# A change to a kernel

A Trainium2 kernel in raw Bass. Each change is traced through the code before it is run; then its result is given, and at the end why.

## The inputs

From the reference program:

~~~python
D_MODEL = 2048
BATCH = 1
SEQ = 256
DEPTH = 2
CHUNK = 64
N_MIXERS = 3
EPS = 1e-6
DA_HEAD_DIM = 128
DA_HEADS = D_MODEL // (2 * DA_HEAD_DIM)
DA_VALUE_DIM = 2 * DA_HEAD_DIM
Q_BLOCK = 128
S5_GROUP = 16
S5_GROUPS = D_MODEL // S5_GROUP
S5_STATE = 64
S5_DT_MIN = 0.001
S5_DT_MAX = 0.1
RET_QK_DIM = 256
RET_HEADS = D_MODEL // RET_QK_DIM
RET_V_DIM = 2 * RET_QK_DIM
ROPE_BASE = 10000.0
D_FF = 4 * D_MODEL
N_A = (DEPTH + N_MIXERS - 1) // N_MIXERS
N_B = (DEPTH + N_MIXERS - 2) // N_MIXERS
N_C = DEPTH // N_MIXERS
F32 = jnp.float32
DEPTH_2 = 1
FOX_HEAD_DIM = 128
FOX_WIDTH = D_MODEL // 2
FOX_HEADS = FOX_WIDTH // FOX_HEAD_DIM
RWKV_HEAD_DIM = 64
RWKV_WIDTH = D_MODEL // 2
RWKV_HEADS = RWKV_WIDTH // RWKV_HEAD_DIM
DECAY_LORA = max(32, int(round(D_MODEL ** 0.5 * 1.8 / 32)) * 32)
AAA_LORA = max(32, int(round(D_MODEL ** 0.5 * 1.8 / 32)) * 32)
RMS_EPS = 1e-6
GN_EPS = 64e-5
L2_EPS = 1e-12
FOX_COLS = sum(FOX_SIZES)
RWKV_COLS = sum(RWKV_SIZES)
def setup_inputs(seed=0):
    out = dict(first_inputs(seed))
    for name, value in second_inputs(seed + 1).items():
        if name != "x":
            out[name + "_2"] = value
    return out
def setup_inputs(seed=0):
    import zlib
    import numpy as np
    out = dict(_drawn_inputs(seed))
    spreads = {}
    factors = {'a_subln': 3.411,
     'b_a_re': 64.0,
     'b_a_im': 30.12,
     'b_log_dt': 36.576,
     'b_b_re': 41.192,
     'b_b_im': 44.288,
     'b_c_re': 42.984,
     'b_c_im': 45.912,
     'fox_forget_bias_2': 21.92,
     'rwkv_w2_2': 4.965,
     'rwkv_a0_2': 5.784,
     'rwkv_r_k_2': 3.746,
     'rwkv_ln_w_2': 4.389,
     'rwkv_ln_b_2': 8.0}
    for name, (base, spread) in spreads.items():
        noise = np.random.default_rng([zlib.crc32(name.encode()), seed]).standard_normal(out[name].shape)
        drawn = base * np.exp(spread * noise) if base else spread * noise
        out[name] = __import__('jax').numpy.asarray(drawn.astype(out[name].dtype))
    for name, factor in factors.items():
        out[name] = (out[name] * factor).astype(out[name].dtype)
    return out
~~~

## The kernel

This version passes the check below. Parts that the changes do not touch are left out, as marked.

~~~python
import math
from contextlib import ExitStack
import concourse.bass as bass
from concourse import mybir
F32 = mybir.dt.float32
F32R = mybir.dt.float32r
ALU = mybir.AluOpType
ACT = mybir.ActivationFunctionType
AX = mybir.AxisListType.X
P = 128
S = 256
MT = S // P
D = 2048
KT = D // P
NW = 512
# ... lines 16 to 21 left out
SPLIT = 4
# ... lines 23 to 27 left out
DA_HEADS = 8
# ... lines 29 to 35 left out
F_ITEMS = F_HEADS * MT
F_SCALE = F_HD ** -0.5
R_HD = 64
R_HEADS = H1 // R_HD
# ... lines 40 to 45 left out
TC = 64
# ... lines 47 to 79 left out
    def mark(self, sem, ins, *name):
        self.passed += 1
        assert self.value[name] == self.passed, (name, self.passed, self.value[name])
        ins.then_inc(sem, 1)
def da_groups():
# ... lines 85 to 92 left out
    names += [("o", DA_HEADS - 2 + e) for e in range(2)]
    return {name: n for n, name in enumerate(names)}
def da_steps():
    pe, act, dve = [], [], []
# ... lines 97 to 107 stand in the diff
            if n < 4:
                dve += ([("low", i)] if i % 2 else []) + [("mask", i), ("max", i), ("nmax", i)]
# ... lines 110 to 112 left out
def fox_steps():
# ... lines 114 to 116 left out
    for n in range(F_ITEMS + 3):
        sums, turns, probs, scores = n >= 3, 2 <= n <= F_ITEMS + 1, 1 <= n <= F_ITEMS, n < F_ITEMS
        pe += [("fv", n - 3)] * sums + [("ft", n - 2)] * turns + [("fs", n)] * scores
        act += [("fv", n - 3)] * sums + [("ft", n - 2)] * turns + [("fe", n)] * scores
        dve += [("fr", n - 1), ("fp", n - 1)] * probs
        dve += ([("fc", n)] * (n % 2) + [("fm", n), ("fx", n), ("fn", n)]) * scores
    act += [("sz", 0), ("sz", 1)]
    for m in range(MT):
        dve += [("oz", m), ("og", m)]
    return pe, act, dve
def rwkv_steps():
# ... lines 128 to 138 stand in the diff
             ("yb", m), ("yv", m), ("ob", m)] for m in range(MT)]
    ends[1] = [(name, 1) for name in ("mu", "nm", "yc", "y2", "vs", "sr", "yn", "yw", "ob")]
    early = {2: ends[0][0:2], 3: ends[0][2:3], 4: ends[0][3:4], 5: ends[0][4:5]}
    for m in range(MT):
# ... lines 143 to 145 left out
        dve += [(name, m, k) for k in range(2) for name in ("gi", "x0", "xi")] + [("xt", m, k) for k in range(2)]
# ... lines 147 to 183 left out
        self.chunk = 0
# ... lines 185 to 194 left out
def build(nc, I, out):
    with ExitStack() as ctx:
        def sb(name, shape, dt=F32):
            return ctx.enter_context(nc.sbuf_tensor(name, shape, dt))
        def sem(name):
            return ctx.enter_context(nc.semaphore(name))
# ... lines 201 to 205 left out
        def at(region, offset_kib, name, shape, dt=F32):
            base, size = regions[region]
            nbytes = 4 * math.prod(shape[1:])
            assert offset_kib * 1024 + nbytes <= size, (name, offset_kib, nbytes, size)
            return nc.alloc_sbuf_tensor_at(name, shape, dt, offset=base + int(offset_kib * 1024))
# ... lines 211 to 214 left out
        area("stg", 8)
        area("low", 2)
        area("gain", 8)
        stg = at("stg", 0, "stgs", [P, 2, MT, NW])
        gain = at("gain", 0, "gains", [P, D])
# ... lines 220 to 227 stand in the diff
        gain2 = at("mix", 16, "gain2", [P, D])
        qT = at("hid", 0, "qT", [P, KT, S])
        kT = at("hid", 16, "kT", [P, KT, S])
# ... lines 231 to 292 left out
        zb = at("hid", 24, "zb", [P, MT, H1])
# ... lines 294 to 296 left out
        sgH = [at("mix", 16 * m, f"sgH{m}", [P, H1], F32R) for m in range(MT)]
        sgL = [at("mix", 16 * m + 4, f"sgL{m}", [P, H1], F32R) for m in range(MT)]
        E1 = [at("mix", 16 * m, f"E1{m}", [P, H1]) for m in range(MT)]
        E2 = [at("mix", 16 * m + 4, f"E2{m}", [P, H1]) for m in range(MT)]
        sg = [at("mix", 16 * m + 8, f"sg{m}", [P, H1]) for m in range(MT)]
        sa = [at("mix", 16 * m + 12, f"sa{m}", [P, H1]) for m in range(MT)]
        zs = at("mix", 24, "zs", [P, MT, H1])
        kkh = [at("mix", 32, "kkh0", [P, H1]), at("hid", 0, "kkh1", [P, H1])]
        bt = [at("mix", 36, "bt0", [P, H1]), at("gain", 4, "bt1", [P, H1])]
        par = at("gain", 0, "par", [P, H1])
        tmp = at("gain", 4, "tmp", [P, H1])
        A4 = [at("xt", 8 + 16 * e, f"A4{e}", [P, 8, 4, TC]) for e in range(2)]
        XG = [at("stg", 4 * k, f"XG{k}", [P, 8, 2, TC]) for k in range(2)]
        QE = at("mix", 40, "QE", [P, R_HEADS, TC])
        QO = [at("hid", 4, "QO0", [P, R_HEADS, TC]), at("hid", 8, "QO1", [P, R_HEADS, TC])]
        AV = at("mix", 44, "AV", [P, R_HEADS, R_HD])
# ... lines 313 to 331 left out
        rsm = sb("rsm", [P, 10, R_HEADS])
# ... lines 333 to 338 left out
        decay = sb("decay", [P, 2, P])
# ... lines 340 to 352 left out
        RPE, RACT, RDVE = Steps(rpe_names), Steps(ract_names), Steps(rdve_names)
# ... lines 354 to 359 left out
        small = sb("small", [P, 256])
# ... lines 361 to 377 left out
        eps = small[:, 80:81]
# ... lines 379 to 384 left out
        acc = [[ctx.enter_context(nc.psum_tensor(f"acc{a}{m}", [P, NW], F32)) for m in range(MT)] for a in range(2)]
# ... lines 386 to 405 left out
        group_done = sem("group_done")
        group_high = sem("group_high")
        group_free = sem("group_free")
        low_term = sem("low_term")
        square_done = sem("square_done")
        hid_high = sem("hid_high")
        hid_low = sem("hid_low")
# ... lines 413 to 448 left out
        shift_out = sem("shift_out")
# ... lines 450 to 457 left out
        r_pe, r_act, r_dve = sem("r_pe"), sem("r_act"), sem("r_dve")
# ... lines 459 to 469 left out
        def _(sp):
# ... lines 471 to 506 left out
            def load_f(b):
                n = b % 3
                src = f_dram.rearrange("h p (q e) r s -> p h q (e r s)", e=2)[:, :, b]
                sp.dma_start(ft[:, n].rearrange("p (h e) r s -> p h (e r s)", h=2), src).then_inc(ft_in[n], 16)
            def s5_stream(c_last, last_load):
# ... lines 512 to 516 left out
                for b in range(2):
                    sp.wait_ge(phases_out[b], 16 * 4)
# ... lines 519 to 527 stand in the diff
                        sp.wait_ge(s_pe, SPE["g", k - 1])
                        load_g(k + 2)
                    if 4 <= k + 1 < S5_B:
                        sp.wait_ge(s_pool, SPOOL["zs", k - 3])
                        load_r(k + 1)
                    if 3 <= k:
                        sp.wait_ge(s_pe, SPE["y", k - 3])
                        load_f(k)
# ... lines 536 to 593 left out
        def _(pool):
# ... lines 595 to 598 left out
            nc.gpsimd.memset(eps, EPS).then_inc(const_a, 1)
# ... lines 600 to 658 left out
            def s5_tables():
# ... lines 660 to 677 left out
                wide = [P, S5_C // 4, S5_P]
# ... lines 679 to 735 left out
                for m in range(MT):
                    part = choose[:, m].rearrange("p (h a i) -> p h a i", h=2, a=MT)[:, :, m]
# ... lines 738 to 786 left out
            def s5_states():
                for b in range(S5_B):
# ... lines 789 to 794 left out
                    SPOOL.mark(s_pool, nc.gpsimd.tensor_tensor(zz[:, 1], blocks[:, 1:3], table(1), ALU.mult), "zs", b)
                    if b >= 2:
                        pool.wait_ge(s_pe, SPE["y", b - 2])
                    pool.wait_ge(s_pool, SPOOL["zs", b])
# ... lines 799 to 801 left out
            def previous_tokens():
                for n in range(8):
                    par = 1 - n % 2
                    pool.wait_ge(acc_free, 2 * (SECOND_FILL + 8 + n) + 6)
                    pool.wait_ge(shift_out, 2 * n + 1)
                    pool.dma_start(prev[1:P], stg[0:P - 1, par]).then_inc(prev_in, 16)
                    pool.dma_start(prev[0:1, 1], stg[P - 1:P, par, 0]).then_inc(prev_in, 16)
                    if n:
                        pool.dma_start(mixmu[:], I["rwkv_shift_mix_2"][:, n * NW:(n + 1) * NW].broadcast_to([P, NW])).then_inc(mixmu_in, 16)
            def delta_parameters():
# ... lines 812 to 814 left out
                for m in range(MT):
# ... lines 816 to 818 left out
                    if m == 0:
                        pool.wait_ge(shift_out, 17)
                        bcast("rwkv_k_k_2", par[:], r_par_in)
                for m in range(MT):
                    if m:
                        pool.wait_ge(r_dve, RDVE["kt", m - 1])
                        bcast("rwkv_k_k_2", par[:], r_par_in)
                    pool.wait_ge(r_dve, RDVE["kk0", m])
                    bcast("rwkv_k_a_2", par[:], r_par_in)
                    pool.wait_ge(r_dve, RDVE["ka", m])
# ... lines 829 to 851 left out
        def _(pe):
# ... lines 853 to 877 left out
            def hidden(c, fill, lead=False):
                for half in range(2):
                    pe.wait_ge(acc_free, (fill + half) * 2 + 2)
                    for i in range(HALF):
                        j = half * HALF + i
                        wide = [w[:, j % SPLIT].rearrange("p u (a n) -> p (u a) n", a=2) for w in (wH, wL)]
# ... lines 884 to 887 left out
                        pe.wait_ge(high_done, c * UNITS + (j + 1))
# ... lines 889 to 895 stand in the diff
                        pe.wait_ge(split_done, c * UNITS + (j + 1 + RAW))
                        for u in range(2 * UK):
                            k = 2 * UK * i + u
                            for m in range(MT):
                                last = nc.tensor.matmul(acc[half][m][:, 0:S], wide[1][:, u, m * P:(m + 1) * P], xH[:, k],
                                                        start=False, stop=k == KT - 1)
# ... lines 902 to 944 left out
            def mlp(after=None, tail=False):
                c0, f0, q0 = t.chunk, t.fill, t.square
                def block_of(b, lead=False, after=None, tail=False):
# ... lines 948 to 951 left out
                    for c in range(4):
                        product(b * 8 + (c0 + 4 + c), b * 12 + (f0 + 8 + c), c % 2, hH, hL,
                                mid=lead_mid(c - 1) if c and tail else None,
                                first=(lambda j: pe.wait_ge(hid_low, b * 8 + (q0 + j + 1))) if c == 0 else None)
# ... lines 956 to 993 left out
            def scores(i):
                h, qt = i // 2, i % 2
                nk = (qt + 1) * P
                if i % 4 == 0:
                    pe.wait_ge(group_free, g0 + DG["k", h // 2, 1] + 3)
                if i >= 2:
                    pe.wait_ge(d_dve, DDVE["mask", i - 2])
                for b in range(2):
                    last = nc.tensor.matmul(wk[i % 2][:, b, 0:nk], qT[:, 2 * h + b, qt * P:qt * P + P],
                                            kT[:, 2 * h + b, 0:nk], start=True, stop=True)
                DPE.mark(d_pe, last, "score", i)
# ... lines 1005 to 1012 left out
            def sums(i):
# ... lines 1014 to 1019 left out
                DPE.mark(d_pe, last, "sum", i)
            def turn_heads(j):
                for h in (2 * j, 2 * j + 1):
                    pe.wait_ge(d_dve, DDVE["norm", 2 * h + 1])
# ... lines 1024 to 1034 stand in the diff
                if kind < 2:
                    if w:
                        items(w - 1, 4 * kind + i)
                elif i < 2:
                    if w and i == 0:
                        pe.wait_ge(d_act, DACT["out", 4 * w - 1])
                    qk_turns(w, i)
                else:
                    if w and i == 2:
                        turn_heads(w - 1)
                    if w == 3:
                        items(3, i - 2)
# ... lines 1047 to 1276 left out
            def slot(p):
                n = p - 2
                if n < 0:
                    return
                if 3 <= n < F_ITEMS + 3:
                    fox_sums(n - 3)
                if 2 <= n < F_ITEMS + 2:
                    fox_turn(n - 2)
                if n < F_ITEMS:
                    fox_scores(n)
# ... lines 1287 to 1364 left out
            half = [slice(0, TC), slice(TC, P)]
# ... lines 1366 to 1487 left out
            pe.wait_ge(r_dve, RDVE["S", 1, 1])
# ... lines 1489 to 1493 left out
            for c in range(4):
                for j in range(UNITS):
                    par = j // HALF
                    if j % HALF == 0:
# ... lines 1498 to 1500 left out
                        elif par:
                            pe.wait_ge(r_dve, RDVE["ob", 1])
# ... lines 1503 to 1559 left out
        def _(act):
            t = Tally()
            def split(c, half, small=False, units=None):
                for j in units or range(half * HALF, half * HALF + HALF):
                    loads = j // RAW + 1
                    act.wait_ge(raw_in[j % RAW], c * (16 * UNITS // RAW) + (16 * loads * (2 if small else 1) + t.extra))
                    act.wait_ge(unit_used, c * UNITS + (j + 1))
                    n = LC if small else NW
                    nc.scalar.copy(wH[:, j % SPLIT, :, 0:n], raw[:, j % RAW, :, 0:n]).then_inc(high_done, 1)
# ... lines 1569 to 1581 left out
            def head_chunks(slot, evac, last):
                for k in range(12):
                    c = t.chunk + k
                    split(c, 1, units=(4, 5))
                    slot(k, 0)
                    split(c, 1, units=(6, 7))
                    slot(k, 1)
# ... lines 1589 to 1595 stand in the diff
                    last(i)
                    split(t.chunk, 1, units=(4 + i,))
                last(4)
            def slot_chunks(slot, evac):
                for k in range(8):
                    c = t.chunk + k
                    split(c, 1, units=(4, 5, 6))
                    slot(3 * k)
# ... lines 1604 to 1612 left out
            def high(n, nh, bank, dst):
                act.wait_ge(group_done, n + 1)
                nc.scalar.copy(dst, tp[bank][:]).then_inc(group_high, 1)
# ... lines 1616 to 1619 left out
            def norm(ready):
# ... lines 1621 to 1630 left out
                nc.scalar.activation(std, ss, ACT.Sqrt, bias=eps, scale=1.0 / D).then_inc(std_done, 1)
# ... lines 1632 to 1649 left out
            def lead_root():
                act.wait_ge(ssum_done, t.norm)
                nc.scalar.activation(std, ss, ACT.Sqrt, bias=eps, scale=1.0 / D).then_inc(std_done, 1)
# ... lines 1653 to 1658 left out
                lead_root()
            def mlp(after=None, ready=added, tail=False):
# ... lines 1661 to 1680 stand in the diff
                            added(c - 5)
                            lead_square(c - 5)
                            lead_high(c - 5)
# ... lines 1684 to 1690 stand in the diff
                block_of(0, after, entry=True)
                if after:
# ... lines 1693 to 1725 left out
            def qk_turned(w, kind):
                for g in range(2):
# ... lines 1728 to 1730 left out
                    nc.scalar.copy(dst[:, k:k + 2], tp[g][:]).then_inc(group_free, 1)
            def qkv_out(c):
# ... lines 1733 to 1736 left out
                for m in range(MT):
# ... lines 1738 to 1742 left out
                    nc.scalar.activation(dst, acc[c % 2][m][:], ACT.Copy, scale=rstd[:, m:m + 1]).then_inc(acc_free, 1)
            def exps(i):
                nk = (i % 2 + 1) * P
                act.wait_ge(d_dve, DDVE["nmax", i])
                for b in range(2):
                    e = ms[:, i % 2, b, 0:nk]
                    DACT.mark(d_act, nc.scalar.activation(e, e, ACT.Exp, bias=anm[:, i % 2, b:b + 1], scale=DA_HD ** -0.5,
                                                          accum_out=asum[:, i % 2, b:b + 1]), "exp", i, b)
            def turned_probs(i):
                act.wait_ge(group_done, g0 + DG["p", i] + 1)
                if i >= 2:
                    act.wait_ge(d_pe, DPE["sum", i - 2])
                nk = (i % 2 + 1) * P
                nc.scalar.copy(pT[:, i % 2].rearrange("p k q -> p (k q)")[:, 0:nk], tp[i % 2][:, 0, 0:nk]).then_inc(group_free, 1)
            def outs(i):
                h, qt = i // 2, i % 2
                act.wait_ge(d_pe, DPE["sum", i])
                o = oa[:, qt, h * DA_VD:(h + 1) * DA_VD]
                DACT.mark(d_act, nc.scalar.copy(o, tp[i % 2][:, 1]), "out", i)
                act.wait_ge(d_act, DACT["out", i])
                DACT.mark(d_act, nc.scalar.activation(osq[:], o, ACT.Square, accum_out=oss[:, i:i + 1]), "sq", i)
# ... lines 1764 to 1770 left out
            def items(j, n):
                if 3 <= n < 7:
                    outs(4 * j + n - 3)
                if 2 <= n < 6:
                    turned_probs(4 * j + n - 2)
                if n < 4:
                    exps(4 * j + n)
                if n == 7:
                    head_norm(j)
            def slot(c, i):
                w, kind = c // 3, c % 3
                if c == 0:
                    first_root(i)
                if kind < 2:
                    if w:
                        items(w - 1, 4 * kind + i)
                elif i < 2:
                    qk_turned(w, i)
                else:
                    if w and i == 2:
# ... lines 1791 to 1797 stand in the diff
            split(c0 + 1, 0)
            t.chunk += 4
# ... lines 1800 to 1833 left out
            nc.scalar.activation(std, ss, ACT.Sqrt, bias=eps, scale=1.0 / D).then_inc(std_done, 1)
            t.norm += 1
            act.wait_ge(rs_summed, 1)
            nc.scalar.copy(rs4, tp[0][:, 0, 0:S5_L]).then_inc(rs_in, 1)
# ... lines 1838 to 1880 left out
            for k in range(S5_B + 5):
# ... lines 1882 to 1892 left out
                if k >= 6 and k % 2 == 0:
                    j = (k - 6) // 2
                    act.wait_ge(group_done, n0 + j + 1)
                    nc.scalar.copy(hH[:, j:j + 9:8].rearrange("p k (n s) -> p k s n", s=S5_L),
                                   acc[1][1][:].rearrange("p (k s n) -> p k s n", k=2, s=S5_L)).then_inc(group_high, 1)
# ... lines 1898 to 1909 left out
            def gate(c):
# ... lines 1911 to 1915 left out
                for m in range(MT):
                    bank = acc[0][m][:] if c else tp[m][:].rearrange("p a s -> p (a s)")
                    nc.scalar.activation(stg[:, (c // 2) % 2, m], bank, ACT.Sigmoid).then_inc(acc_free, 1)
# ... lines 1919 to 1947 left out
            def second_turned(c):
                if c < 4:
                    for g in range(2):
# ... lines 1951 to 1953 left out
                        nc.scalar.copy(dst[:, k:k + 2], tp[g][:]).then_inc(group_free, 1)
# ... lines 1955 to 1958 left out
            def second_out(c):
# ... lines 1960 to 1962 left out
                for m in range(MT):
# ... lines 1964 to 1971 left out
                    if m == 0:
                        if 2 <= c < 4:
                            act.wait_ge(group_done, g0 + 2 * (c - 1))
                        if 11 <= c < 19:
                            act.wait_ge(shift_out, 2 * (c - 10) + 1)
# ... lines 1977 to 1980 left out
                    elif c > 16:
                        nc.scalar.activation(dst, src, ACT.Sigmoid, scale=r).then_inc(acc_free, 1)
                    else:
                        nc.scalar.activation(dst, src, ACT.Copy, scale=r).then_inc(acc_free, 1)
                if c > 16:
                    n = c - 17
                    act.wait_ge(acc_free, 2 * (f0 + 16 + n) + 6)
                    act.dma_start(gates[n // 4][:, :, (n % 4) * NW:(n % 4 + 1) * NW], stg[:, c % 2]).then_inc(gate_out[c % 2], 16)
# ... lines 1989 to 2004 left out
            def slot(p):
                n = p - 2
                if p == 0:
                    small_out()
                if 3 <= n < F_ITEMS + 3:
                    fox_out(n - 3)
                if 2 <= n < F_ITEMS + 2:
                    fox_turned(n - 2)
                if 0 <= n < F_ITEMS:
                    fox_exp(n)
                if n == F_ITEMS + 3:
                    for m in range(MT):
                        FACT.mark(f_act, nc.scalar.activation(fk[:, 4 * m:4 * m + 4].rearrange("p a s -> p (a s)"), fz[:, m],
                                                              ACT.Sigmoid), "sz", m)
# ... lines 2019 to 2021 left out
            B = [acc[0][0], acc[0][1], acc[1][0], acc[1][1]]
            B = [b[:] for b in B] + C
            halves = [slice(0, NW), slice(NW, H1)]
            def factor(name, dst, bank, m):
                nc.scalar.activation(dst[:, halves[0]], C[bank], ACT.Exp, scale=NEG_DECAY)
                RACT.mark(r_act, nc.scalar.activation(dst[:, halves[1]], C[bank + 1], ACT.Exp, scale=NEG_DECAY), name, m)
# ... lines 2028 to 2043 stand in the diff
                    nc.scalar.activation(sg[m][:, halves[0]], C[0], ACT.Sigmoid)
                    RACT.mark(r_act, nc.scalar.activation(sg[m][:, halves[1]], C[1], ACT.Sigmoid), "sigw", m)
                    act.wait_ge(r_act, RACT["sigw", m])
# ... lines 2047 to 2052 stand in the diff
                    RACT.mark(r_act, nc.scalar.activation(E1[m][:], E1[m][:], ACT.Exp, scale=NEG_DECAY), "E1", m)
# ... lines 2054 to 2060 stand in the diff
                    if s == 7:
                        act.wait_ge(r_dve, RDVE["bt", m])
                    for i in range(2 * s - 14, 2 * s - 10):
                        dst = (bkT if i < 4 else kkrT)[m][:, 4 * (i % 2):4 * (i % 2) + 4, (i // 2) % 2]
                        act.wait_ge(r_pe, RPE["T", m, i])
                        RACT.mark(r_act, nc.scalar.copy(dst, C[i % 4].rearrange("p (a t) -> p a t", a=4)), "T", m, i)
# ... lines 2067 to 2073 left out
            def end(m):
                act.wait_ge(r_dve, RDVE["vs", m])
# ... lines 2076 to 2104 left out
            def load_gates(c):
                if c == 1:
                    act.wait_ge(r_dve, RDVE["lz", 1])
# ... lines 2108 to 2139 left out
            for m in range(MT):
# ... lines 2141 to 2144 left out
                nc.scalar.activation(std[:, m:m + 1], ss[:, m:m + 1], ACT.Sqrt, bias=eps, scale=1.0 / D).then_inc(fin_std, 1)
# ... lines 2146 to 2151 left out
        def _(dve):
            t = Tally()
            def split(c, half, small=False, units=None):
                for j in units or range(half * HALF, half * HALF + HALF):
                    dve.wait_ge(high_done, c * UNITS + (j + 1))
                    n = LC if small else NW
                    nc.vector.tensor_tensor(wL[:, j % SPLIT, :, 0:n], raw[:, j % RAW, :, 0:n],
                                            wH[:, j % SPLIT, :, 0:n].bitcast(F32), ALU.subtract).then_inc(split_done, 1)
# ... lines 2160 to 2172 left out
            def head_chunks(slot, last):
                for k in range(12):
                    c = t.chunk + k
                    split(c, 1, units=(4, 5))
                    slot(k, 0)
                    split(c, 1, units=(6, 7))
                    slot(k, 1)
                    split(c + 1, 0, units=(0, 1))
                    slot(k, 2)
# ... lines 2182 to 2192 stand in the diff
                    c = t.chunk + k
                    split(c, 1, units=(4, 5, 6))
                    slot(3 * k)
                    split(c, 1, units=(7,))
                    split(c + 1, 0, units=(0, 1))
                    slot(3 * k + 1)
# ... lines 2199 to 2204 left out
            def low(nh, bank, dH, dL):
                dve.wait_ge(group_high, nh + 1)
                nc.vector.tensor_tensor(dL, tp[bank][:], dH.bitcast(F32), ALU.subtract).then_inc(group_free, 1)
            def low_of(g):
                low(t.high + g, g % 2, xH[:, 2 * g:2 * g + 2], xL[:, 2 * g:2 * g + 2])
# ... lines 2210 to 2241 left out
            def add_scaled(c, par, cols):
                done(c)
                for m in range(MT):
                    x = X[:, m, cols]
                    nc.vector.scalar_tensor_tensor(x, acc[par][m][:], rstd_sq[:, m:m + 1], x, ALU.mult, ALU.add).then_inc(acc_free, 1)
# ... lines 2247 to 2259 left out
            def add_to_x(c, par, cols):
                done(c)
                for m in range(MT):
                    nc.vector.tensor_tensor(X[:, m, cols], X[:, m, cols], acc[par][m][:], ALU.add).then_inc(acc_free, 1)
            def mlp(after=None, tail=None):
                lead_ends(1)
                nc.vector.tensor_tensor(rstd_sq, rstd, rstd, ALU.mult).then_inc(scale_own, 1)
                t.scale += 1
# ... lines 2268 to 2290 stand in the diff
                            lead_low(c - 5)
# ... lines 2292 to 2298 stand in the diff
                            if tail:
# ... lines 2300 to 2344 left out
            def first_root(i):
# ... lines 2346 to 2349 left out
                if i == 3:
                    dve.wait_ge(lam_exp, 1)
                    nc.vector.tensor_tensor(nlam, lame[:, 1:2], lame[:, 0:1], ALU.subtract).then_inc(lam_step, 1)
# ... lines 2353 to 2357 left out
            def masks(i):
                nk = (i % 2 + 1) * P
                m = ms[:, i % 2, :, 0:nk]
                dve.wait_ge(d_pe, DPE["score", i])
# ... lines 2362 to 2397 left out
            def items(j, n):
                if 1 <= n < 5:
                    probs(4 * j + n - 1)
                if n < 4:
                    masks(4 * j + n)
                if n == 7:
                    head_norm(j)
            def slot(c, i):
                w, kind = c // 3, c % 3
                if c == 0:
                    first_root(i)
                if kind < 2:
                    if w:
                        items(w - 1, 4 * kind + i)
                elif i >= 2:
                    if w and i == 2:
                        head_low(w - 1)
                    if w == 3:
                        items(3, i - 2)
# ... lines 2417 to 2478 left out
            def input_matrices(n):
                wide = [P, S5_P, S5_C]
# ... lines 2481 to 2490 left out
            def phases():
                dve.wait_ge(s5_turn, 1)
                for g in range(2):
                    half = slice(64 * g, 64 * g + 64)
                    src = wk[0][half].rearrange("p a s -> p (a s)")[:, 0:3 * P].rearrange("p (v s g) -> p v s g", v=3, g=2)
                    nc.vector.tensor_copy(srs[half], src[:, :, :, g]).then_inc(s5_back, 1)
            def turned_matrices(b, dst, sign):
                for g in range(2):
                    half = slice(64 * g, 64 * g + 64)
# ... lines 2500 to 2583 left out
            wide = [P, MT, S5_L]
# ... lines 2585 to 2624 left out
            for k in range(S5_B + 5):
# ... lines 2626 to 2630 left out
                if k >= 6 and k % 2 == 0:
# ... lines 2632 to 2634 left out
                    nc.vector.tensor_tensor(tokens(hL), acc[1][1][:].rearrange("p (k s n) -> p k s n", k=2, s=S5_L),
                                            tokens(hH).bitcast(F32), ALU.subtract).then_inc(group_free, 1)
# ... lines 2637 to 2646 left out
            def glu(c):
# ... lines 2648 to 2650 left out
                for m in range(MT):
# ... lines 2652 to 2654 left out
                    nc.vector.tensor_tensor(g, g, acc[1][m][:], ALU.mult).then_inc(acc_free, 1)
# ... lines 2656 to 2707 left out
            def shift_mix(n):
# ... lines 2709 to 2711 left out
                if n == 0:
                    dve.wait_ge(shift_out, 1)
                o = dst[:, :, (n % 2) * NW:(n % 2 + 1) * NW]
                mu = mixmu[:].unsqueeze(1).broadcast_to([P, MT, NW])
                nc.vector.tensor_tensor(o, prev[:], stg[:, c % 2], ALU.subtract).then_inc(shift_mul, 1)
# ... lines 2717 to 2721 left out
                nc.vector.tensor_tensor(o, o, stg[:, c % 2], ALU.add).then_inc(shift_out, 2)
            nc.vector.memset(prev[0:1, 0], 0.0).then_inc(shift_out, 1)
# ... lines 2724 to 2748 left out
            def fox_gated():
                for m in range(MT):
                    sz = fk[:, 4 * m:4 * m + 4].rearrange("p a s -> p (a s)")
                    dve.wait_ge(f_act, FACT["sz", m])
# ... lines 2753 to 2755 left out
            def slot(p):
                n = p - 2
                if p == 0:
                    dve.wait_ge(f_act, FACT["nc",])
                    FDVE.mark(f_dve, nc.vector.scalar_tensor_tensor(nct[32:32 + F_HEADS], tp[1][0:F_HEADS, 0], -1.0 / F_SCALE,
                                                                    nct[0:F_HEADS].bitcast(F32), ALU.mult, ALU.subtract), "ncl")
                if 1 <= n <= F_ITEMS:
                    fox_prob(n - 1)
                if 0 <= n < F_ITEMS:
                    fox_mask(n)
                if p == 23:
                    fox_gated()
                if p >= 4 and p % 3 == 1:
                    shift_mix((p - 4) // 3)
# ... lines 2770 to 2775 left out
            wide = lambda t: t.unsqueeze(2).broadcast_to([P, R_HEADS, R_HD])
# ... lines 2777 to 2779 left out
            def step(ins, *name):
                RDVE.mark(r_dve, ins, *name)
            def own(*name):
                dve.wait_ge(r_dve, RDVE[name])
            def normed_keys(m):
                if m:
                    dve.wait_ge(r_pe, RPE["T", m - 1, 7])
                kk = kkh[m]
                dve.wait_ge(r_par_in, 16 * (3 * m + 1))
                step(TT(kk[:], kr[:, m], par[:], ALU.mult), "kk0", m)
                own("kk0", m)
# ... lines 2791 to 2796 stand in the diff
                step(nc.vector.tensor_scalar(rsm[:, 1], rsm[:, 1], L2_EPS, None, ALU.max), "kkm", m)
                own("kkm", m)
# ... lines 2799 to 2812 stand in the diff
                dve.wait_ge(r_pe, RPE["cum", m])
                for q in range(2):
                    cols = slice(q * NW, (q + 1) * NW)
                    step(TT(E1[m][:, cols], C[q], sg[m][:, cols], ALU.add), "sum", m, q)
            def bonus(m):
                own("k'", m)
                step(TT(tmp[:], rr[:, m], kr[:, m], ALU.mult), "bo0", m)
# ... lines 2820 to 2823 left out
                step(nc.vector.tensor_reduce(rsm[:, 8 + m], hd(tmp[:]), AX, ALU.add), "bon", m)
            def decayed(m):
                dve.wait_ge(r_act, RACT["E3", m])
# ... lines 2827 to 2830 left out
            def prep_slot(p):
# ... lines 2832 to 2834 left out
                if p == 10:
                    for i in range(MT):
                        dve.wait_ge(r_act, RACT["sz", i])
                        step(TT(zb[:, i], zb[:, i], zs[:, i], ALU.mult), "zz", i)
                m, s = (p - 3) // 10, (p - 3) % 10
                if not 0 <= m < MT:
                    return
# ... lines 2842 to 2848 stand in the diff
                    running(m)
# ... lines 2850 to 2882 left out
            def end_gated(m):
# ... lines 2884 to 2886 left out
                dve.wait_ge(r_act, RACT["sd", m])
# ... lines 2888 to 2906 left out
            def end_last():
                y = yy[1]
                dve.wait_ge(r_act, RACT["sd", 1])
# ... lines 2910 to 2917 left out
            for m in range(MT):
# ... lines 2919 to 2977 left out
                dve.wait_ge(r_act, RACT["Y", m, 1])
# ... lines 2979 to 2996 left out
            def gated(c, g):
                dve.wait_ge(unit_used, (c0 + c) * UNITS + ((g + 1) * HALF + SPLIT))
                dve.wait_ge(gates_in[c % 2], 32 * (c // 2 + 1))
                for m in range(MT):
                    v = gg[:, c % 2, g, m]
                    TT(v, v, acc[g][m][:], ALU.mult).then_inc(acc_free, 1)
# ... lines 3003 to 3065 left out
~~~

## The check

Each version is built for the chip and then run in the instruction-level simulator with its race detector on. The run must end, and the outputs must be finite and agree with the reference within bounds. A version can fail by a data race, a semaphore race, a deadlock, NaN or inf, wrong values, a read of memory that it has not written, or a refusal by the build. The simulator fills memory that was never written with NaN and refuses most reads of bytes that still belong to an earlier tile. The race detector takes semaphore waits and drains, with what follows from them, as order. Queue order serves between TensorE's matmuls and transposes, except in the row-tile case below; on another engine it does not order a compute instruction's write after an earlier compute instruction's read, whatever the distance. It also counts as data races, when nothing orders them, two engines on one PSUM bank and 32-partition quadrant, reads included; two matmuls from different row tiles of one tiling mode into one bank and quadrant; and two Pool instructions in which different Q7 cores both read or both write the same 16 partitions, the cores being counted from each operand's start partition. A wait on an engine's compute instruction covers its earlier compute instructions. Most reads of SBUF or PSUM bytes last written under another tensor's name are refused, padding included.

## Change 1, to the kernel above

~~~diff
--- before.py
+++ after.py
@@ -97,11 +97,11 @@
     for j in range(DA_HEADS // 2):
         for n in range(7):
             i = 4 * j + n
+            sums, scores = [("sum", i - 3)] * (n >= 3), [("score", i)] * (n < 4)
+            pe += scores + sums if j == DA_HEADS // 2 - 1 else sums + scores
             if n >= 3:
-                pe += [("sum", i - 3)]
                 act += [("out", i - 3), ("sq", i - 3)]
             if n < 4:
-                pe += [("score", i)]
                 act += [("exp", i, 0), ("exp", i, 1)]
             if 1 <= n <= 4:
                 dve += [("rs", i - 1), ("c1", i - 1), ("e1", i - 1), ("prob", i - 1)]
@@ -128,11 +128,11 @@
     pe, act, dve = [], [], [("one",)]
     for m in range(MT):
         pe += [("lin", m), ("cum", m), ("tot", m)] + [("T", m, i) for i in range(8)]
-        act += [("decay",)] * (m == 0) + [("sqrt", m), ("sigw", m), ("sgH", m), ("siga", m)]
-        act += [("sz", i) for i in range(MT)] * (m == 0)
+        act += [("decay",)] * (m == 0) + [("sigw", m), ("sgH", m), ("siga", m)]
+        act += [("sz", i) for i in range(MT)] * (m == 0) + [("sqrt", m)]
         act += [("E2", m), ("E1", m), ("E0", m), ("E3", m), ("lam", m)] + [("T", m, i) for i in range(8)]
-        dve += [("kk0", m), ("kk2", m), ("kks", m), ("kkm", m), ("kkr", m), ("kk", m), ("sgL", m)]
-        dve += [("ka", m), ("k'", m), ("b", m), ("sum", m, 0), ("sum", m, 1), ("bo0", m), ("bo1", m), ("bon", m)]
+        dve += [("kk0", m), ("kk2", m), ("kks", m), ("sgL", m), ("ka", m), ("k'", m)]
+        dve += [("kkm", m), ("kkr", m), ("kk", m), ("b", m), ("sum", m, 0), ("sum", m, 1), ("bo0", m), ("bo1", m), ("bon", m)]
         dve += [("kkh", m), ("rh", m), ("bh", m), ("kh", m), ("bt", m), ("kt", m)]
         dve += [("zz", i) for i in range(MT)] * (m == 0)
     ends = [[("mu", m), ("nm", m), ("yc", m), ("y2", m), ("vs", m), ("bv", m), ("sr", m), ("yn", m), ("yw", m),
@@ -220,8 +220,8 @@
         area("xt", 32)
         area("hid", 32)
         area("mix", 48)
-        xHL = at("xt", 0, "xHL", [P, 2, KT, S], F32R)
-        xH, xL = xHL[:, 0], xHL[:, 1]
+        xHL = at("xt", 0, "xHL", [P, KT, 2, S], F32R)
+        xH, xL = xHL[:, :, 0], xHL[:, :, 1]
         hH = at("hid", 0, "hH", [P, KT, S], F32R)
         hL = at("hid", 16, "hL", [P, KT, S], F32R)
         xn = at("mix", 0, "xn", [P, MT, D])
@@ -519,9 +519,10 @@
                 for b in range(3):
                     load_g(b)
                     load_r(b)
-                    load_f(b)
-                    if b == 1:
-                        last_load()
+                load_f(0)
+                last_load()
+                load_f(1)
+                load_f(2)
                 load_r(3)
                 for k in range(1, S5_B):
                     if 3 <= k + 2 < S5_B:
@@ -889,7 +890,7 @@
                         for u in range(2 * UK):
                             k = 2 * UK * i + u
                             for m in range(MT):
-                                nc.tensor.matmul(acc[half][m][:], wide[0][:, u, m * P:(m + 1) * P], xHL[:, :, k],
+                                nc.tensor.matmul(acc[half][m][:], wide[0][:, u, m * P:(m + 1) * P], xHL[:, k].rearrange("p e s -> p (e s)"),
                                                  start=k == 0, stop=False)
                         if lead and j == 1:
                             lead_turn(3)
@@ -1024,11 +1025,13 @@
                     turn(g0 + DG["o", h], [(oa[:, m, (2 * h + k) * P:(2 * h + k + 1) * P], tp[h % 2][:, k, m * P:m * P + P])
                                            for k in range(2) for m in range(MT)])
             def items(j, n):
+                if j == 3 and n < 4:
+                    scores(4 * j + n)
                 if 3 <= n < 7:
                     sums(4 * j + n - 3)
                 if 2 <= n < 6:
                     turn_probs(4 * j + n - 2)
-                if n < 4:
+                if j < 3 and n < 4:
                     scores(4 * j + n)
             def slot(c, i):
                 w, kind = c // 3, c % 3
@@ -1589,7 +1592,8 @@
                     split(c + 1, 0, units=(0, 1))
                     slot(k, 2)
                     split(c + 1, 0, units=(2, 3))
-                    slot(k, 3)
+                    if k < 11:
+                        slot(k, 3)
                     evac(k)
                 t.chunk += 12
                 for i in range(4):
@@ -1661,20 +1665,24 @@
                 lead_ends(ready, 1)
                 c0, f0, q0 = t.chunk, t.fill, t.square
                 def block_of(b, after=None, entry=False, tail=False):
+                    def part(h):
+                        return stg[:, h % 2, :, h // 2 % 2 * S:(h // 2 % 2 + 1) * S]
                     def high_of(h):
                         act.wait_ge(square_done, b * 8 + (q0 + h + 1))
-                        nc.scalar.copy(hH[:, 2 * h:2 * h + 2], stg[:, h % 2, :, 0:S]).then_inc(hid_high, 1)
+                        nc.scalar.copy(hH[:, 2 * h:2 * h + 2], part(h)).then_inc(hid_high, 1)
                     def low_terms(h):
                         act.wait_ge(unit_used, (b * 8 + (c0 + h // 2)) * UNITS + (h % 2 * HALF + HALF + SPLIT))
-                        if h >= 2:
-                            act.wait_ge(hid_low, b * 8 + (q0 + h - 1))
+                        if h >= 4:
+                            act.wait_ge(hid_low, b * 8 + (q0 + h - 3))
                         for m in range(MT):
-                            nc.scalar.copy(stg[:, h % 2, m, 0:S], acc[h % 2][m][:, S:2 * S]).then_inc(low_term, 1)
+                            nc.scalar.copy(part(h)[:, m], acc[h % 2][m][:, S:2 * S]).then_inc(low_term, 1)
                     for c in range(8):
                         if c or not entry:
                             split(b * 8 + (c0 + c), 1)
                         if 1 <= c <= 4:
-                            high_of(2 * c - 1)
+                            high_of(2 * c - 2)
+                        if c == 4:
+                            high_of(7)
                         if c < 4:
                             low_terms(2 * c)
                         if tail and c >= 5:
@@ -1684,7 +1692,8 @@
                         last = after and b == FB - 1 and c == 7
                         split(b * 8 + (c0 + c + 1), 0, units=(0, 1, 2) if last else None)
                         if c < 4:
-                            high_of(2 * c)
+                            if c:
+                                high_of(2 * c - 1)
                             low_terms(2 * c + 1)
                         if after:
                             after(c)
@@ -1791,7 +1800,25 @@
                         head_high(w - 1)
                     if w == 3:
                         items(3, i - 2)
-            head_chunks(slot, qkv_out, lambda i: items(3, 2 + i))
+            def last_items(i):
+                if i == 0:
+                    turned_probs(12)
+                    exps(13)
+                    exps(14)
+                if i == 1:
+                    outs(12)
+                    turned_probs(13)
+                    turned_probs(14)
+                    exps(15)
+                if i == 2:
+                    outs(13)
+                    nc.scalar.activation(small[:, 117:118], eps, ACT.Sqrt)
+                if i == 3:
+                    outs(14)
+                    turned_probs(15)
+                if i == 4:
+                    outs(15)
+            head_chunks(slot, qkv_out, last_items)
             head_norm(3)
             head_high(3)
             c0 = t.chunk
@@ -2028,16 +2055,10 @@
             def prep_slot(p):
                 if p == 2:
                     RACT.mark(r_act, nc.scalar.copy(decayR[:], decay[:]), "decay")
-                if p == 5:
-                    act.wait_ge(shift_out, 17)
-                    for i in range(MT):
-                        RACT.mark(r_act, nc.scalar.activation(zs[:, i], zb[:, i], ACT.Sigmoid), "sz", i)
                 m, s = (p - 3) // 10, (p - 3) % 10
                 if not 0 <= m < MT:
                     return
                 if s == 1:
-                    act.wait_ge(r_dve, RDVE["kks", m])
-                    RACT.mark(r_act, nc.scalar.activation(rsm[:, 1], rsm[:, 0], ACT.Sqrt), "sqrt", m)
                     act.wait_ge(r_pe, RPE["lin", m])
                     if m:
                         act.wait_ge(r_dve, RDVE["zz", 1])
@@ -2047,6 +2068,13 @@
                     RACT.mark(r_act, nc.scalar.copy(sgH[m][:], sg[m][:]), "sgH", m)
                     nc.scalar.activation(sa[m][:, halves[0]], C[2], ACT.Sigmoid)
                     RACT.mark(r_act, nc.scalar.activation(sa[m][:, halves[1]], C[3], ACT.Sigmoid), "siga", m)
+                    if m == 0:
+                        act.wait_ge(shift_out, 17)
+                        for i in range(MT):
+                            RACT.mark(r_act, nc.scalar.activation(zs[:, i], zb[:, i], ACT.Sigmoid), "sz", i)
+                if s == 2:
+                    act.wait_ge(r_dve, RDVE["kks", m])
+                    RACT.mark(r_act, nc.scalar.activation(rsm[:, 1], rsm[:, 0], ACT.Sqrt), "sqrt", m)
                 if s == 3:
                     act.wait_ge(r_dve, RDVE["sum", m, 1])
                     RACT.mark(r_act, nc.scalar.activation(E2[m][:], E1[m][:], ACT.Exp, scale=-NEG_DECAY), "E2", m)
@@ -2054,7 +2082,7 @@
                     act.wait_ge(r_dve, RDVE["bon", m])
                     factor("E0", bt[m], 0, m)
                     factor("E3", par, 2, m)
-                if s == 6:
+                if s == 5:
                     act.wait_ge(r_pe, RPE["tot", m])
                     RACT.mark(r_act, nc.scalar.activation(lamT[:, m].rearrange("p a c -> p (a c)"), C[3][:, 0:2 * R_PAIRS], ACT.Exp), "lam", m)
                 if s in (7, 9):
@@ -2182,11 +2210,15 @@
                     if k < 11:
                         split(c + 1, 0, units=(2, 3))
                     slot(k, 3)
-                split(t.chunk + 12, 0, units=(2, 3))
                 t.chunk += 12
-                for i in range(4):
-                    last(i)
-                    split(t.chunk, 1, units=(4 + i,))
+                split(t.chunk, 0, units=(2,))
+                last(0)
+                split(t.chunk, 0, units=(3,))
+                split(t.chunk, 1, units=(4,))
+                last(1)
+                last(2)
+                split(t.chunk, 1, units=(5, 6, 7))
+                last(3)
                 last(4)
             def slot_chunks(slot, evac):
                 for k in range(8):
@@ -2268,23 +2300,27 @@
                 dve.wait_ge(scale_own, t.scale)
                 c0, f0, q0 = t.chunk, t.fill, t.square
                 def block_of(b, after=None, entry=False, tail=None):
+                    def part(h):
+                        return stg[:, h % 2, :, h // 2 % 2 * S:(h // 2 % 2 + 1) * S]
                     def low_of(h):
                         dve.wait_ge(hid_high, b * 8 + (q0 + h + 1))
-                        nc.vector.tensor_tensor(hL[:, 2 * h:2 * h + 2], stg[:, h % 2, :, 0:S],
+                        nc.vector.tensor_tensor(hL[:, 2 * h:2 * h + 2], part(h),
                                                 hH[:, 2 * h:2 * h + 2].bitcast(F32), ALU.subtract).then_inc(hid_low, 1)
                     def squared(h):
                         for m in range(MT):
                             dve.wait_ge(low_term, b * 16 + (2 * (q0 + h) + m + 1))
-                            r = stg[:, h % 2, m, 0:S]
+                            r = part(h)[:, m]
                             nc.vector.tensor_tensor(r, r, acc[h % 2][m][:, 0:S], ALU.add).then_inc(acc_free, 1)
                         dve.wait_ge(acc_free, b * 24 + (2 * (f0 + h) + 6))
-                        r = stg[:, h % 2, :, 0:S]
+                        r = part(h)
                         nc.vector.scalar_tensor_tensor(r, r, 0.0, r, ALU.max, ALU.mult).then_inc(square_done, 1)
                     for c in range(8):
                         if c or not entry:
                             split(b * 8 + (c0 + c), 1)
                         if 1 <= c <= 4:
-                            low_of(2 * c - 1)
+                            low_of(2 * c - 2)
+                        if c == 4:
+                            low_of(7)
                         if c < 4:
                             squared(2 * c)
                         if tail and c >= 5:
@@ -2292,7 +2328,8 @@
                         last = after and b == FB - 1 and c == 7
                         split(b * 8 + (c0 + c + 1), 0, units=(0, 1, 2) if last else None)
                         if c < 4:
-                            low_of(2 * c)
+                            if c:
+                                low_of(2 * c - 1)
                             squared(2 * c + 1)
                         else:
                             add_scaled(b * 8 + (c0 + c), c % 2, slice((c - 4) * NW, (c - 3) * NW))
@@ -2791,6 +2828,9 @@
                 step(TT(tmp[:], kk[:], kk[:], ALU.mult), "kk2", m)
                 own("kk2", m)
                 step(nc.vector.tensor_reduce(rsm[:, 0], hd(tmp[:]), AX, ALU.add), "kks", m)
+            def decays_low(m):
+                dve.wait_ge(r_act, RACT["sgH", m])
+                step(TT(sgL[m][:], sg[m][:], sgH[m][:].bitcast(F32), ALU.subtract), "sgL", m)
             def keys_scaled(m):
                 kk = kkh[m]
                 dve.wait_ge(r_act, RACT["sqrt", m])
@@ -2799,14 +2839,13 @@
                 step(nc.vector.reciprocal(rsm[:, 2], rsm[:, 1]), "kkr", m)
                 own("kkr", m)
                 step(TT(hd(kk[:]), hd(kk[:]), wide(rsm[:, 2]), ALU.mult), "kk", m)
-                dve.wait_ge(r_act, RACT["sgH", m])
-                step(TT(sgL[m][:], sg[m][:], sgH[m][:].bitcast(F32), ALU.subtract), "sgL", m)
             def keys_mixed(m):
                 dve.wait_ge(r_act, RACT["siga", m])
                 dve.wait_ge(r_par_in, 16 * (3 * m + 2))
                 step(nc.vector.scalar_tensor_tensor(tmp[:], sa[m][:], -1.0, par[:], ALU.add, ALU.mult), "ka", m)
                 own("ka", m)
                 step(nc.vector.scalar_tensor_tensor(kr[:, m], tmp[:], 1.0, kr[:, m], ALU.add, ALU.mult), "k'", m)
+                keys_scaled(m)
                 own("kk", m)
                 step(TT(sa[m][:], kkh[m][:], sa[m][:], ALU.mult), "b", m)
             def running(m):
@@ -2842,7 +2881,7 @@
                 if s == 0:
                     normed_keys(m)
                 if s == 1:
-                    keys_scaled(m)
+                    decays_low(m)
                 if s == 2:
                     keys_mixed(m)
                 if s == 3:
~~~

### Trace

1. The diff, in order.
   - `da_steps`, PE `items`: for j = 3, scores come before sums.
   - `rwkv_steps`: sqrt moves after siga and sz; kkm, kkr and kk move after k'.
   - `xHL` goes from `[P, 2, KT, S]` to `[P, KT, 2, S]`, still at xt 0. `xH` and `xL` become strided views, and `hidden` reads `xHL[:, k]`.
   - `s5_stream`: load order.
   - ACT `head_chunks` skips slot(11, 3). `last_items` is new and writes `small[:, 117:118]`.
   - MLP, ACT and DVE: four `stg` parts instead of two; high and low come later.
   - ACT `prep_slot`: sz, sqrt and lam move.
   - DVE `head_chunks`: tail splits move.
   - DVE RWKV: `decays_low` is split out, and `keys_scaled` is called inside `keys_mixed`.

2. Scores before sums. At n = 3 the list gives score 15, then sum 12; the code runs `scores(15)`, then `sums(12)`. At n = 4 both give sum 13. `scores(15)` waits for mask 13, which DVE issues in items(3, 1). The marks agree and no cycle appears.

3. ACT tail. Slot(11, 3) held only `items(3, 1)`, that is exps(13), and `last_items(0)` now has it. The marks run exp 13, exp 14, out 12, sq 12, exp 15, out 13, out 14, out 15, as in the list. Can `turned_probs(12)` ahead of exps(13) hang? It needs PE's turn of p12, hence prob 12 from DVE items(3, 1) and score 14 after mask 12; neither needs exp 13. `turned_probs(14)` needs prob 14, from DVE `last(1)`. DVE reaches that after splits 3 and 4, and ACT does unit 4 just before its own `last(1)`. DVE's `last(2)` needs exp 15, which ACT issues before unit 5. No cycle shows among the printed waits; PE's positions between units are left out. The Sqrt into column 117 reads `eps`, already used by ACT; the map of `small` is partly left out.

4. DVE tail. `t.chunk += 12` now precedes the splits, so `split(t.chunk, 0, units=(2,))` is the same chunk. Units 2, 3, 4, 5, 6, 7 each occur once, in order, so the counts of `split_done` hold.

5. MLP parts. `part(h)` takes stg[h % 2], columns 0:256 or 256:512 by h // 2 % 2, so slots repeat every four. `low_terms(4)` waits for hid_low q0 + 1, which is low_of(0), the last reader of that slot; h = 7 waits for q0 + 4, low_of(3). ACT runs low 0, low 1; high 0, low 2, high 1, low 3; and so on to high 6, high 7 at c = 4, so the counts stay in order. At c = 4 the first split half needs PE's units 0 to 3, hence low_of(0..3), all issued by c = 2. The next block's `low_terms(0)` lies behind PE units that waited for all eight low terms. Closed.

6. RWKV keys. `kks` reads `tmp`, and `ka` now writes `tmp` without the wait for sqrt between. Is that write after read ordered? `decays_low` and the siga wait do not follow kks, and VectorE queue order does not serve. Between s = 0 and s = 2 the slot pattern of `slot_chunks`, if used here, puts five or six units. DVE's split j after kks feeds PE, PE's `unit_used` lets ACT make unit j + 4, and DVE waits for its `high_done` before s = 2. That chain covers kks. The marks run kk0, kk2, kks, sgL, ka, k', kkm, kkr, kk, b, as listed; `own("kk", m)` precedes b's in-place write of `sa`.

7. ACT prep. sz runs after siga at m = 0 and keeps its wait for shift_out 17; sqrt follows with its kks wait. lam at s = 5 waits for tot; PE's place for tot is left out. The S5 load order keeps the same loads and per-buffer semaphores.

8. The new `xHL`. One k row now takes 2 × 256 × 4 = 2048 bytes, so k sits at xt 2k KiB with high and low side by side. `xHL[:, k]` flattens to 512 contiguous floats, high then low, matching the accumulator halves. The operand is legal. Which other tensors share xt? `A4 = [at("xt", 8 + 16 * e, ...)]` has 8 × 4 × 64 × 4 = 8192 bytes each: 8 to 16 and 24 to 32 KiB. In the old layout xH held 0 to 16 and xL 16 to 32, so A4 covered exactly k = 8..15 of both. In the new one A4[0] covers k = 4..7 and A4[1] covers k = 12..15, both halves.

9. Is k = 0..7 alive while A4 is used? The last product that reads `xH` and `xL` takes `par = j // HALF`. Its second half waits for `RDVE["ob", 1]`, the end of RWKV, and `gated(c, g)` multiplies `acc[g]` by separate gates, so tiles 0..7 appear to be the forget-attention output and 8..15 RWKV's. That first half needs high and low copies, 16 KiB. While A4 is in use, hid holds kkh1, QO and zb; mix holds kkh0, bt0, QE and AV; gain holds bt1; stg holds XG. The gap A4 left at xt 0..8 and 16..24 is exactly k = 0..7 of the old xH and xL, which fits operands turned before the delta steps and kept through them. The turning lines are left out, so this rests on the printed offsets.

10. Following it: tiles 4..7 are written as xHL, then the A4[0] writes land on xt 8..16, then PE reads `xH[:, 4..7]` and `xL[:, 4..7]` in the first half of that product. Those bytes were last written under the name A4. Tiles 0..3 survive, and 8..15 are rewritten after `ob`.

11. Weighing. The head tail, MLP parts and key reordering close on printed waits. The relayout leaves A4 at offsets fitted to the old split, and the likeliest outcome is a read of xHL bytes that A4 has overwritten, refused before any comparison of values. The residual doubt is whether the first eight tiles are turned only after the delta steps. The forecast is a refused read.

Verdict before the run: it reads memory that it has not written, or goes out of bounds (chance of passing: 33 in 100).

### Result

The version failed with a data race.

~~~text
RaceCondition: Single-core race (core 0)
WRITE(xHL_51) without proper synchronization with prior op WRITE(A40_145) which is DVE instruction #1924, but this WRITE is only synchronized with DVE instructions through #1922.
Prior Instruction I-29484 : DVE TensorTensor wait:S[r_pe]>=23 out=[dt.float32@A40_145_set:[[2048, 128], [1, 512]]] in=[dt.float32@acc00_set:[[512, 128], [1, 512]], dt.float32@mask2_set:[[256, 128], [0, 4], [128, 2], [1, 64]]] op=AluOpType.mult  update:S[r_dve]++1
Current Instruction I-25227 : ACT TensorCopy wait:S[group_done]>=91 out=[dt.float32r@xHL_51_set+2048:[[8192, 128], [512, 2], [1, 256]]] in=[dt.float32@tp0_set:[[512, 128], [1, 512]]]  update:S[group_high]++1
~~~

## Trying a fix

Steps 8 and 10 found this overlap. Element offset 2048 with steps of 512 is tiles 4 and 5, at xt 8 KiB, where A40 starts. The run reports unordered writes, ACT's copy against DVE's multiply #1924. A4 must cover only tiles 8 to 15, now xt 16 to 32.

~~~diff
--- before.py
+++ after.py
@@ -306,5 +306,5 @@
         par = at("gain", 0, "par", [P, H1])
         tmp = at("gain", 4, "tmp", [P, H1])
-        A4 = [at("xt", 8 + 16 * e, f"A4{e}", [P, 8, 4, TC]) for e in range(2)]
+        A4 = [at("xt", 16 + 8 * e, f"A4{e}", [P, 8, 4, TC]) for e in range(2)]
         XG = [at("stg", 4 * k, f"XG{k}", [P, 8, 2, TC]) for k in range(2)]
         QE = at("mix", 40, "QE", [P, R_HEADS, TC])
~~~

Each A4 tensor takes 8 KiB, so the pair fills xt 16 to 32 exactly, and tiles 0 to 7 keep 0 to 16 for both halves, as in the old layout. The tiles that A4 displaces are the same 8 to 15, so earlier and later uses should stay ordered. The risk is a left-out tensor placed at xt 16 to 24, or a later fault in the MLP or last product that this race hid. A pass is likely. Chance of passing: 80 in 100.

The patched version passed the check.

The pass confirms that moving `A4` removes the race and that no left-out neighbour objects; the patched version was not run on a chip. It cures the fault, adds no wait and gives up nothing of the change. The forecast's "as in the old layout" is false of the offsets: tiles 0 to 7 then lay at xt 0 to 8 and 16 to 24. Step 10 found the bytes but a refused read, not this race.

## Why change 1 failed

The deciding rule is the check's: two accesses to the same bytes on different engines, at least one of them a write, need an order by waits or drains. In the earlier kernel no such order was needed here. xH k = 0..7 lay at xt 0 to 8 KiB and xL at 16 to 24 KiB, while `A4` held the two gaps, so disjoint addresses protected the copies, not a semaphore.

A chip could be harmed too: the Trainium skill's architecture page calls unsynchronised access to the same memory a real hazard, and whichever write lands second replaces the other tensor's data, which is harmless only if that data has no reader left.

The trace in hindsight. Steps 8 to 10 found the right buffers and bytes, but step 10 chose the wrong event. It said "tiles 4..7 are written as xHL, then the A4[0] writes land", resting on step 9's "turned before the delta steps and kept through them". No wait was quoted for that order, and the run found none that covered the prior `A4` write. In the report the `A4` write is the prior operation and the copy of tiles 4 and 5 the current one, so that copy did not come before all the `A4` writes, and the reading of steps 9 and 10 was false for it.

The printed code gave a hint. `high` waits only for `group_done` and then copies to `dst`, so an order that puts the copy after DVE's `A4` writes has to come through PE or through a wait that ACT passed earlier. The question after step 8 should have been which semaphore orders an A4 write with a copy of k = 4..7. The turning lines are left out, so none could be shown, and a race deserved at least as much weight as a refused read.

Step 6 leaned on "the slot pattern of `slot_chunks`, if used here", which is conditional; the patched version keeps those lines and the check accepted them.

To carry over. When a tensor that shares a region is laid out anew, recompute in bytes which slices each neighbour now covers. For every new overlap with a write in it, look for the wait or drain that orders the two accesses across engines, because the old disjoint offsets may have been the only protection.
